# A change to a kernel

A Trainium2 kernel in Tile for eight cores. Each change is traced through the code before it is run; then its result is given, and at the end why.

## The inputs

From the reference program:

~~~python
D_MODEL = 1024
BATCH = 1
SEQ = 512
DEPTH = 2
MEM_LEN = 256
D_FF = 2816
FFN_RES = 0.5
EPS = 1e-6
MIX_W = D_MODEL
CONV_W = D_MODEL // 4
CONV_LEN = 3
HG_HEAD_DIM = 64
HG_W = 3 * D_MODEL // 8
HG_HEADS = HG_W // HG_HEAD_DIM
HG_EXP_CLIP = 80.0
RW_HEAD_DIM = 64
RW_W = MIX_W - CONV_W - HG_W
RW_HEADS = RW_W // RW_HEAD_DIM
RW_DECAY_RANK = 64
RW_A_RANK = 64
RW_G_RANK = 128
RW_PROJ = 3 * RW_W + RW_DECAY_RANK + RW_A_RANK + RW_G_RANK
RW_SPLITS = (RW_W, 2 * RW_W, 3 * RW_W, 3 * RW_W + RW_DECAY_RANK, 3 * RW_W + RW_DECAY_RANK + RW_A_RANK)
RW_DECAY_SCALE = 0.606531
RW_GN_EPS = 64e-5
CONV_PROJ = 3 * CONV_W
HG_PROJ = 4 * HG_W
IN_W = CONV_PROJ + HG_PROJ + RW_PROJ
CHUNK = 64
XA_HEADS = 4
XA_HEAD_DIM = D_MODEL // XA_HEADS
kernel_name = 'hybrid_conv_hgrn2_rwkv7_macaron_memxattn'
_drawn_inputs = setup_float32
def setup_float32(seed: int = 0) -> dict:
    key = jax.random.key(0)
    ks = iter(jax.random.split(key, 40))
    nrm = lambda shape, scale: jax.random.normal(next(ks), shape, jnp.float32) * scale
    gain = lambda shape: 1.0 + nrm(shape, 0.02)
    L, D = DEPTH, D_MODEL
    return {
        'x': nrm((BATCH, SEQ, D), 1.0),
        'mem': nrm((BATCH, MEM_LEN, D), 1.0),
        'ffn1_norm': gain((L, D)),
        'ffn1_w_in': nrm((L, D, 2 * D_FF), D ** -0.5),
        'ffn1_w_out': nrm((L, D_FF, D), D_FF ** -0.5),
        'mix_norm': gain((L, D)),
        'w_mix_in': nrm((L, D, IN_W), D ** -0.5),
        'w_mix_out': nrm((L, MIX_W, D), MIX_W ** -0.5),
        'conv_w': nrm((L, CONV_LEN, CONV_W), CONV_LEN ** -0.5),
        'conv_b': nrm((L, CONV_W), 0.02),
        'hgrn_lb_logits': nrm((L, HG_W), 0.1),
        'hgrn_norm': gain((L, HG_W)),
        'rwkv_mu': jax.random.uniform(next(ks), (L, RW_PROJ), jnp.float32),
        'rwkv_w0': nrm((L, RW_W), 0.5),
        'rwkv_w2': nrm((L, RW_DECAY_RANK, RW_W), RW_DECAY_RANK ** -0.5),
        'rwkv_a0': nrm((L, RW_W), 0.1),
        'rwkv_a2': nrm((L, RW_A_RANK, RW_W), RW_A_RANK ** -0.5),
        'rwkv_g2': nrm((L, RW_G_RANK, RW_W), RW_G_RANK ** -0.5),
        'rwkv_k_k': 0.85 + nrm((L, RW_W), 0.05),
        'rwkv_k_a': 1.0 + nrm((L, RW_W), 0.05),
        'rwkv_r_k': nrm((L, RW_HEADS, RW_HEAD_DIM), 0.1),
        'rwkv_ln_w': gain((L, RW_W)),
        'rwkv_ln_b': nrm((L, RW_W), 0.02),
        'xattn_norm': gain((L, D)),
        'mem_norm': gain((L, D)),
        'xattn_wq': nrm((L, D, D), D ** -0.5),
        'xattn_wkv': nrm((L, D, 2 * D), D ** -0.5),
        'xattn_wo': nrm((L, D, D), D ** -0.5),
        'ffn2_norm': gain((L, D)),
        'ffn2_w_in': nrm((L, D, 2 * D_FF), D ** -0.5),
        'ffn2_w_out': nrm((L, D_FF, D), D_FF ** -0.5),
        'final_norm': gain((D,)),
    }
def setup_float32(seed=0):
    import zlib
    import numpy as np
    out = dict(_drawn_inputs(seed))
    spreads = {}
    factors = {'ffn1_norm': 3.542,
     'conv_b': 4.554,
     'hgrn_lb_logits': 8.0,
     'hgrn_norm': 6.198,
     'rwkv_a0': 2.974,
     'rwkv_k_k': 8.0,
     'rwkv_ln_w': 7.092,
     'rwkv_ln_b': 6.776,
     'xattn_norm': 8.0,
     'mem_norm': 8.0,
     'ffn2_norm': 5.441,
     'final_norm': 2.901}
    for name, (base, spread) in spreads.items():
        noise = np.random.default_rng([zlib.crc32(name.encode()), seed]).standard_normal(out[name].shape)
        drawn = base * np.exp(spread * noise) if base else spread * noise
        out[name] = jnp.asarray(drawn.astype(out[name].dtype))
    for name, factor in factors.items():
        out[name] = (out[name] * factor).astype(out[name].dtype)
    return out
def setup_inputs():
    return {k: jnp.asarray(v).astype(jnp.bfloat16) for k, v in setup_float32(0).items()}
~~~

## The kernel

This version passes the check below. Parts that the changes do not touch are left out, as marked.

~~~python
import numpy as np
import ml_dtypes
import concourse.bass as bass
from concourse import mybir
F32 = mybir.dt.float32
BF = mybir.dt.bfloat16
F16 = mybir.dt.float16
AF = mybir.ActivationFunctionType
OP = mybir.AluOpType
AX = mybir.AxisListType
G8 = [list(range(8))]
ALL = ("core_a", "core_b", "hbm")
D, S, T, KT, FF, FFC = 1024, 512, 64, 8, 2816, 352
TH = T + 2
# ... lines 15 to 21 left out
def _constants():
    p = np.arange(128)
    t = np.arange(64)
    same = (p[:, None] // 64 == p[None, :] // 64).astype(np.float32)
# ... lines 26 to 43 left out
    for k, v in parts.items():
        offs[k] = (o, o + v.shape[1])
        o += v.shape[1]
        cols.append(v)
# ... lines 48 to 50 left out
    V, A, P, PE, SY = nc.vector, nc.scalar, nc.gpsimd, nc.tensor, nc.sync
# ... lines 52 to 54 left out
def _body(tc, nc, ins, outs, es):
    V, A, P, PE, SY = nc.vector, nc.scalar, nc.gpsimd, nc.tensor, nc.sync
    pool = es.enter_context(tc.sbuf_pool(name="sb", bufs=1))
    big = es.enter_context(tc.sbuf_pool(name="big", bufs=1))
# ... lines 59 to 63 left out
    def sb(shape, dt=BF, name=None, tag=None, bufs=1):
# ... lines 65 to 70 left out
    def sw_(shape, dt=F32, name=None, r=0):
        cnt[0] += 1
        n = 4 if dt == F32 else 2
        for d in shape[1:]:
            n *= d
        t = big.tile(list(shape), dt, name=f"{name}_{cnt[0]}", offset=bo[r])
        bo[r] += (n + 31) // 32 * 32
        assert bo[r] <= (REG[1], REG[2], BIG)[r], (r, name, bo)
        return t
    def at(shape, name, off, dt=F32):
        cnt[0] += 1
        return big.tile(list(shape), dt, name=f"{name}_{cnt[0]}", offset=off)
    def after(dma, inst):
        tc.add_manual_dep(dma.ins, inst.ins.name, mybir.DependencyInfo(mybir.DependencyClass.Sync, mybir.DependencyReason.DATA), reason="load window")
    class phase:
# ... lines 86 to 89 left out
        def __enter__(self):
            ps_ = [c.__enter__() for c in self.cm]
            cur.append(ps_[0])
            psp.append(dict(zip(self.keys, ps_[1:])))
# ... lines 94 to 105 left out
    def bc(ap, axis, n):
        a = ap.unsqueeze(axis)
        shape = list(a.shape)
        shape[axis] = n
        return a.to_broadcast(shape)
    def coll(pairs):
        with tc.collective(replica_groups=G8, shared_outs=[o for o, _, _, _ in pairs], sems=len(pairs)) as cc:
            incs = []
            for (o, i, kind, pat), sem in zip(pairs, cc.sems):
                incs.append(cc.remote_dma_broadcast_einops(o, i, remote_sem=sem, **{kind: pat}))
            for (o, i, kind, pat), sem, inc in zip(pairs, cc.sems, incs):
                cc.wait_inc(sem, inc, acquire=[o])
    class Coll:
# ... lines 119 to 122 left out
        def send(self, src, kind, pat):
            i = len(self.incs)
            self.incs.append(self.cc.remote_dma_broadcast_einops(self.dsts[i], src, remote_sem=self.cc.sems[i], **{kind: pat}))
# ... lines 126 to 146 left out
    idh = sb([128, 128], F16, name="idh")
    idh3 = sb([128, T], F16, name="idh3")[:]
# ... lines 149 to 185 left out
    for n, dt in [(n, F32) for n in ("sq", "bt", "kt")] + [(n, F16) for n in ("mak", "btm", "ktm", "vp", "A1", "A2", "hv", "kx", "g0", "g1", "g2", "Z0", "Z1", "TT0", "TT1", "NT")]:
        BDt[n] = sb([128, 3, 2, T], dt, name=f"BD{n}")
    KBb = [sb([128, 7, 2, T], F16, name=f"KB{i}") for i in range(3)]
# ... lines 189 to 193 left out
    def p3(n, l):
        return PR2[:, o2[n] + 3 * l:o2[n] + 3 * l + 3]
    hx = sb([128, KT, TH], F32, name="h")
    h = hx[:, :, 2:TH]
    def setup_consts():
        A.dma_start(out=C[:], in_=cdram[:, :])
# ... lines 200 to 202 left out
    def setup_zero():
        P.memset(w2p[:], 0.0)
        P.memset(a2p[:], 0.0)
        for n, dt in [(n, F32) for n in ("sq", "bt", "kt")] + [(n, F16) for n in ("mak", "btm", "ktm", "vp", "A1", "A2", "hv", "kx", "g0", "g1", "g2", "Z0", "Z1", "TT0", "TT1", "NT")]:
# ... lines 207 to 209 left out
    def setup_loads():
# ... lines 211 to 228 left out
        for n in ("hgrn_lb_logits", "hgrn_norm", "rwkv_k_k", "rwkv_k_a", "rwkv_ln_w", "rwkv_ln_b"):
# ... lines 230 to 232 left out
        SY.dma_start(out=st2[r:r + 6, :], in_=rows(ins["rwkv_r_k"][:, :, :].rearrange("l h d -> (l h d)"), "(j p) -> j p"))
        o2["rwkv_r_k"] = r
# ... lines 235 to 252 left out
    def setup_params(n1, n2):
# ... lines 254 to 262 left out
        P.tensor_scalar(omka[:], PR2[:, o2["rwkv_k_a"]:o2["rwkv_k_a"] + 6], -1.0, 1.0, OP.mult, OP.add)
        V.memset(rmask[:], 1.0)
        V.memset(rmask[:, :, 0:1], 0.0)
    def setup_lb():
        V.tensor_tensor(lbm[:], p3("hgrn_lb_logits", 0), p3("hgrn_lb_logits", 1), OP.max)
        P.tensor_tensor(lbe[:, 0:3], p3("hgrn_lb_logits", 0), lbm[:], OP.subtract)
        P.tensor_tensor(lbe[:, 3:6], p3("hgrn_lb_logits", 1), lbm[:], OP.subtract)
        A.activation(lbe[:], lbe[:], AF.Exp)
        P.tensor_tensor(lbm[:], lbe[:, 0:3], lbe[:, 3:6], OP.add)
    def setup_lb2():
        V.reciprocal(lbm[:], lbm[:])
        P.tensor_tensor(lb1[:], lbe[:, 3:6], lbm[:], OP.mult)
        V.tensor_scalar(lb1[:], lb1[:], 0.0, None, OP.max)
        P.tensor_scalar(oml[:], lb1[:], -1.0, 1.0, OP.mult, OP.add)
# ... lines 277 to 280 left out
    def parts(src, shape, hl, name):
        if not hl:
            t = sb(shape, F16, name=name)
# ... lines 284 to 286 left out
        A.copy(hi[:], src)
        V.tensor_tensor(lo[:], src, hi[:], OP.subtract)
        return [hi, lo]
    def sumsq(src, w, hl, tag):
        pn = ps([128, w])
        sq = sb([128, KT, w], F32 if hl else BF, name="nsq", tag=tag)
        A.activation(sq[:], src, AF.Square)
        sr = None
        if hl:
            sr = sb([128, w], F32, name=f"nsr{w}")
            V.tensor_reduce(sr[:], sq[:].rearrange("p k t -> p t k"), axis=AX.X, op=OP.add)
# ... lines 298 to 302 left out
    def rmsnorm(gain, dt=F16, tags=(None, None), src=None, w=T):
# ... lines 304 to 306 left out
        V.tensor_tensor(hg[:], src, bc(gain, 2, w), OP.mult)
# ... lines 308 to 310 left out
        V.tensor_tensor(u[:], hg[:], bc(sd[:], 1, KT), OP.mult)
        return [u]
    def rawnorm(gain, tags=(None, None), src=None, w=T):
# ... lines 314 to 316 left out
        for i in range(2):
            k_ = slice(4 * i, 4 * i + 4)
            V.tensor_tensor(hg[:, k_], src[:, k_], bc(gain[:, k_], 2, w), OP.mult)
            A.copy(u[0][:, k_], hg[:, k_])
# ... lines 321 to 332 left out
    class Norm:
        def __init__(self, gain, w=T, dt=F16, src=None, groups=4):
# ... lines 335 to 339 left out
        def piece(self, a, b):
            k_ = slice(a, b)
            A.activation(self.sq[:, k_], self.src[:, k_], AF.Square)
            V.tensor_tensor(self.hg[:, k_], self.src[:, k_], bc(self.gain[:, k_], 2, self.w), OP.mult)
        def add(self, a, b):
# ... lines 345 to 349 left out
        def out(self, a, b):
            V.tensor_tensor(self.u[:, a:b], self.hg[:, a:b], bc(self.sd[:], 1, b - a), OP.mult)
# ... lines 352 to 357 left out
    class Gather(Norm):
        def __init__(self, gain, halo=False):
            if not halo:
                X["x"] = pool.tile([128, 8448], F16, name="x8", tag="wq")
            dsts = [u.rearrange("p r k t -> p r (k t)") for u in xviews(T)[0]]
            if halo:
# ... lines 364 to 366 left out
                dsts.append(self.hal[:, 1:9].rearrange("p r k t -> p r (k t)"))
# ... lines 368 to 382 left out
    class Final(Norm):
        def __init__(self):
            self.fa = [pool.tile([128, 8, 256], BF, name=f"fa{i}", tag=("Wo", "wo")[i]) for i in range(2)]
            self.c = Coll([f[:] for f in self.fa], "gather")
            super().__init__(PR1[:, o1["final_norm"]:o1["final_norm"] + 8], dt=BF)
        def end(self):
            self.scale()
            fo = sb([128, 2, 256], name="fo")
            for i in range(2):
# ... lines 392 to 396 left out
                (A.copy, V.tensor_copy)[i](fo[:, i], pf[:])
# ... lines 398 to 403 left out
    class MixNorm(Norm):
        def __init__(self):
            super().__init__(g8("mix_norm", 1), w=TH, src=hx[:])
# ... lines 407 to 416 left out
    def ffn_first():
        wi = wis["ffn1", 0]
        Ub = pool.tile([128, 4, 8, 4, TH], BF, name="Ub", tag="wq")
        U = [[Ub[:, 2 * i + q, :, :, 0:T] for q in range(2)] for i in range(2)]
        R = [[Ub[:, 2 * i + q] for q in range(2)] for i in range(2)]
        with phase("ffn", {"ps": 6, "x": 2}), order("PE", "DVE", "Activation"):
# ... lines 423 to 467 left out
            P.tensor_copy(rbx[:], bc(ss[:], 2, 128))
# ... lines 469 to 476 left out
            rso = sb([128, 1, TH], F32, name="rso")
# ... lines 478 to 486 left out
            def gate_out(j, sg):
                cw = cws[j]
                V.tensor_tensor(sg[:cw, :], sg[:cw, :], pg[j][1][:cw, :], OP.mult)
                A.copy(hid[0][:cw, j, :], sg[:cw, :])
# ... lines 491 to 498 left out
            V.tensor_copy(rso[:, :, 2:TH], rsr[:, bass.ds(pid + 1, 1), :])
# ... lines 500 to 508 left out
            snd = [[sb([128, 8, 4, TH], BF, name=f"snd{2 * i + q}") for q in range(2)] for i in range(2)]
# ... lines 510 to 520 left out
            def out_send(m):
# ... lines 522 to 524 left out
                send(hi, po_, mm, TH, A.copy)
                V.tensor_tensor(lo[:, :, mm, 2:TH], po_, hi[:, :, mm, 2:TH], OP.subtract)
# ... lines 527 to 548 left out
            for i in range(2):
                pr = ps([128, 4, TH])
# ... lines 551 to 555 left out
                tmp = sb([128, 4, TH], F32, name="tmp")
                V.tensor_tensor(tmp[:], pr[:], rso[:].to_broadcast([128, 4, TH]), OP.mult)
                V.tensor_tensor(hx[:, 4 * i:4 * i + 4], hx[:, 4 * i:4 * i + 4], tmp[:], OP.add)
# ... lines 559 to 562 left out
    def ffn_(which, l, hooks, nxt):
        wi = wis[which, l]
        w = TH if which == "ffn1" else T
        hw = hx[:, :, TH - w:TH]
# ... lines 567 to 581 left out
        hid = sb([128, 3, 512], F16, name="hid")
        snd = [sb([128, 8, 2, w], F16, name=f"snd{i}") for i in range(4)]
# ... lines 584 to 603 left out
        for m in range(8):
            out_mm(m, (2,) if m < 2 else (0, 1, 2))
            i, mm = divmod(m, 2)
            send(snd[i], po[m][:].rearrange("p (s t) -> p s t", s=8), mm, w, A.copy if m % 2 else V.tensor_copy)
# ... lines 608 to 611 left out
        for i in range(4):
# ... lines 613 to 615 left out
            V.tensor_tensor(hw[:, 2 * i:2 * i + 2], hw[:, 2 * i:2 * i + 2], pr[:], OP.add)
            n.piece(2 * i, 2 * i + 2)
            if i:
                n.add(2 * i - 2, 2 * i)
        n.add(6, 8)
# ... lines 621 to 625 left out
    def kv_load():
# ... lines 627 to 631 left out
        for l in range(2):
            kv = ins["xattn_wkv"][l].rearrange("(k p) n -> p k n", p=128)
            for e in range(2):
                ds.append(SY.dma_start(out=w[l][:, :, e, :], in_=kv[:, :, bass.ds(pid * 128 + D * e, 128)]))
        kvw.extend([mi] + w + [m1[:, 2048:2560].bitcast(F32)])
    kvs = {}
    def kv_rows(a):
        mi = kvw[0]
        if not a:
            kb = kvs["kb"] = pool.tile([128, 8192], BF, name="kb", tag="Wo")
            kvs.update(kbv=[kb[:, 2048 * i:2048 * i + 2048].rearrange("p (k m) -> p k m", k=KT) for i in range(3)])
            kvs.update(pls=[kb[:, 6144:6912], kb[:, 6912:7424].bitcast(F16)], k32=kb[:, 7424:7936].bitcast(F32))
# ... lines 644 to 646 left out
        A.copy(kvs["kbv"][0][:, :, a * 128:a * 128 + 128], pm[:])
# ... lines 648 to 653 left out
    def kv_scales():
        mss, rrow = kvs["mss"], kvw[3]
        rb_ = kvs["k32"].rearrange("p (a b) -> p a b", a=2)
        V.tensor_copy(rb_, bc(mss[:], 2, 128))
        pR = ps([128, 2, 128])
        for a in range(2):
            PE.matmul(pR[:, a, :], lhsT=rb_[:, a, :], rhs=cf["ident"], start=True, stop=True)
        A.copy(rrow, pR[:].rearrange("p a m -> p (a m)"))
    def kv_gains(ks):
        kbv = kvs["kbv"]
        for l in range(2):
            gm = g8("mem_norm", l)
            for k in ks:
# ... lines 667 to 670 left out
                else:
                    P.tensor_scalar(w.bitcast(F16), w, gm[:, k:k + 1], None, OP.mult)
    def kv_mm(l, tag):
        kbv = kvs["kbv"]
        memT = kbv[0]
        W = [t.rearrange("p k (e n) -> p k e n", e=2) for t in kbv[1:3]] if l == 0 else [kvw[2].bitcast(F16)]
# ... lines 677 to 687 left out
    def kv_out(l, pk, pv):
        pls, k32, mss, rrow = kvs["pls"], kvs["k32"], kvs["mss"], kvw[3]
        pl = pls[l]
        if l == 0:
            V.tensor_tensor(k32, pk[:], rrow, OP.mult)
            A.copy(pl[:, 0:256], k32)
# ... lines 694 to 696 left out
        vo = (pl[:, 512:768].bitcast(F16) if l == 0 else pl[:, 256:512]).rearrange("p (a d) -> p a d", a=2)
        V.tensor_tensor(vo, pv[:], bc(mss[:], 2, 128), OP.mult)
    def kv_gather():
        for l in range(2):
            KV[l] = pool.tile([128, 8, 512 if l else 768], F16 if l else BF, name=f"KV{l}", tag=f"KV{l}")
# ... lines 702 to 719 left out
    def xattn_(l, wq, nxt):
        hl = l == 0
        wx = wxs[l]
        if hl:
# ... lines 724 to 732 left out
        if hl:
            qf = sb([128, 8, T], F32, name="qf", tag="nhg")
            V.tensor_tensor(qf[:], pq[:], bc(rs[:], 1, 8), OP.mult)
        qp = parts(qf[:] if hl else pq[:], [128, 8, T], hl, "qp")
        g = nxt()
        Pm = sb([64, 4, 256], F16, name="Pm")
# ... lines 739 to 741 left out
        terms = [(0, 0), (0, 1), (1, 0)] if hl else [(0, 0)]
        sc = []
        for hf in range(2):
# ... lines 745 to 751 left out
            sc.append(pS)
        for hh in range(4):
            A.activation(Pm[:, hh, :], sc[hh // 2][:64, hh % 2, :], AF.Exp, bias=nb[:, hh:hh + 1], scale=1.0 / 16.0, accum_out=sm[:, hh:hh + 1])
        PT = sb([128, 8, T], F16, name="PT")
        Pf = Pm[:].rearrange("p a b -> p (a b)")
        for hf in range(2):
# ... lines 758 to 760 left out
            pp = ps([128, 4, T], F16)
# ... lines 762 to 765 left out
        vo = KV[l][:, :, 512:768].bitcast(F16) if hl else KV[l][:, :, 256:512]
# ... lines 767 to 770 left out
        av = sb([128, 8, T], F16, name="av")
        A.copy(av[:], pav[:])
        ms = order("PE", "DVE", "Activation")
        ms.__enter__()
        for i in range(4):
# ... lines 776 to 779 left out
            V.tensor_tensor(h[:, 2 * i:2 * i + 2], h[:, 2 * i:2 * i + 2], po[:], OP.add)
            g.piece(2 * i, 2 * i + 2)
            if i:
                g.add(2 * i - 2, 2 * i)
        g.add(6, 8)
# ... lines 785 to 805 left out
        Wo = pool.tile([128, KT, D], BF, name="Wo", tag="Wo")
# ... lines 807 to 812 left out
    def mixer(l, Wo, hooks=()):
# ... lines 814 to 816 left out
    def mixer_(l, Wm, Wo, hooks):
        hl = l == 0
        rs, rsT = None, None
        if hl:
            u, rs, sr = rawnorm(g8("mix_norm", l), tags=("pfd", "pf"), src=hx[:], w=TH)
            prt = ps([128, 1])
            for a in range(2):
                PE.matmul(prt[64 * a:64 * a + 64], lhsT=sr[:, 2:TH], rhs=cf["ones"][:, 0:1], start=True, stop=True)
# ... lines 825 to 830 left out
        P3 = [128, 3, T]
        A3 = "p (a b) -> p a b"
        HALF = (slice(0, 64), slice(64, 128))
        def scaled(dst, src, w=T, eng=None):
            if hl:
                V.tensor_tensor(dst, src, bc(rs[:, TH - w:TH], 1, src.shape[1]), OP.mult)
            else:
                (eng or V.tensor_copy)(dst, src)
        YD = BF if hl else F16
        yp = [sb([128, KT, T], YD, name=f"yp{q}") for q in range(nu)]
        def put(ks, src):
            A.copy(yp[0][:, ks], src)
            if hl:
                V.tensor_tensor(yp[1][:, ks], src, yp[0][:, ks], OP.subtract)
        def flat(t, j):
            return t[:, j].rearrange("p a b -> p (a b)")
        def halves(dst, src, eng=A.copy, eng2=None):
            for a in range(2):
                ((eng2 or eng) if a else eng)(dst[HALF[a], :, a, :], src[HALF[a]])
        def proj(pt, i, c, w):
            r, o = wplace(c * 128)
            Wt = Wm[r][:, :, o:o + 128]
            def piece(ks):
                for k in ks:
                    for q in range(nu):
                        PE.matmul(pt[:, i, :], lhsT=Wt[:, k], rhs=u[q][:, k, TH - w:TH], start=(k == 0 and q == 0), stop=(k == KT - 1 and q == nu - 1))
            n = 4 * nu
            return [lambda ks=range(KT * a // nu, KT * (a + 1) // nu): piece(ks) for a in range(nu)]
        def projs(pt, tiles, w=T, i0=0):
# ... lines 860 to 868 left out
        def f32(shape, name, tag=None):
            return sb(shape, F32, name=name, tag=tag)
        def f16(shape, name, tag=None):
            return sb(shape, F16, name=name, tag=tag)
        if hl:
# ... lines 874 to 877 left out
        prw = f32([128, 11, TH], "prw")
        pf = f32([128, 11, T], "pf")
        pfd = f32([128, 11, T], "pfd")
        cur_, prev_ = prw[:, :, 2:TH], prw[:, :, 1:TH - 1]
        def shift(E, a, b):
            E.tensor_tensor(pfd[:, a:b], prev_[:, a:b], cur_[:, a:b], OP.subtract)
            E.tensor_tensor(pfd[:, a:b], pfd[:, a:b], bc(mu[:, a:b], 2, T), OP.mult)
            return E.tensor_tensor(pf[:, a:b], pfd[:, a:b], cur_[:, a:b], OP.add)
        kk_, rr_, vv_ = pf[:, 2:5, :], pf[:, 5:8, :], pf[:, 8:11, :]
        pA, pB = ps([128, 5, TH]), ps([128, 6, TH])
        run(projs(pA, [27, 28, 21, 22, 23], TH))
        scaled(prw[:, 0:2], pA[:, 0:2], TH)
# ... lines 890 to 894 left out
        V.tensor_scalar(win[:, 1, :], win[:, 1, :], 0.5, 0.5, OP.mult, OP.add)
        wp_ = parts(win[:], [128, 2, T], hl, "wain")
        scaled(prw[:, 2:5], pA[:, 2:5], TH)
        shift(V, 2, 5)
        run(projs(pB, [18, 19, 20, 24, 25, 26], TH))
        kk1 = f32(P3, "kk1")
        V.tensor_tensor(kk1[:], kk_, bc(p3("rwkv_k_k", l), 2, T), OP.mult)
        for a in range(2):
            P.tensor_tensor(BDt["sq"][HALF[a], :, a, :], kk1[HALF[a]], kk1[HALF[a]], OP.mult)
        if hl:
# ... lines 905 to 923 left out
        V.tensor_scalar(sw[:, 0:3], sw[:, 0:3], 0.5, 0.5, OP.mult, OP.add)
        a_ = sw[:, 3:6, :]
        cs = f32(P3, "cs")
        V.tensor_tensor_scan(cs[:].rearrange("p a b -> p (a b)"), rmask[:].rearrange("p a b -> p (a b)"), sw[:, 0:3, :].rearrange("p a b -> p (a b)"), 0.0, OP.mult, OP.add)
        EPx = f32([128, 3, 65], "EPx")
        P.memset(EPx[:, :, 0:1], 1.0)
        EN = f32(P3, "EN")
# ... lines 931 to 934 left out
        hvp = f16(P3, "hvp")
        wv_ = Wm[1][:, :, 384:768].rearrange("p k (j a e) -> p k j a e", j=3, a=2)
        def pv_piece(hh, ks):
            for k in ks:
                for q in range(nu):
                    PE.matmul(pV[HALF[hh], :, :], lhsT=u[q][:, k, 2:TH], rhs=wv_[:, k, :, hh, :], start=(k == 0 and q == 0), stop=(k == KT - 1 and q == nu - 1))
        def pv_end():
            if hl:
                A.activation(hvp[:], pV[:], AF.Copy, scale=rsT[:])
            else:
                A.copy(hvp[:], pV[:])
# ... lines 946 to 949 left out
        lf = sw_(P3, name="lf")
        e0 = bo[0]
        ex = sw_([128, 3, 3, T], name="ex")
        ln = sw_([128, 2, 3, T], name="ln")
        rinv = f32([128, 3], "rinv")
        nrinv = f32([128, 3], "nrinv")
        V.tensor_scalar(a_, a_, 0.5, 0.5, OP.mult, OP.add)
        ba = f32(P3, "ba")
        V.tensor_tensor(ba[:], kk1[:], a_, OP.mult)
        V.tensor_scalar(rinv[:], prv[:], 1e-24, None, OP.max)
        V.reciprocal(rinv[:], rinv[:])
        AR = f32([128, 3, 2, T], "AR")
        for a in range(2):
            V.tensor_tensor(BDt["bt"][HALF[a], :, a, :], ba[HALF[a]], EN[HALF[a]], OP.mult)
        V.tensor_tensor(AR[:, :, 0, :], kk1[:], EPx[:, :, 0:64], OP.mult)
        pv_piece(0, range(0, 4))
        scaled(ff_, pF[:], T)
# ... lines 967 to 972 left out
        for j in range(3):
            PE.matmul(pN[:, j], lhsT=flat(BDt["bt"], j), rhs=AR[:, j, 0], start=True, stop=True)
        dPC = sw_(P3, F32, "dPC")
        P.tensor_tensor(dPC[:], bc(cf["idp"], 1, 3), bc(PC, 2, T), OP.mult)
        sur = f32(P3, "sur")
        P.tensor_tensor(sur[:], bc(cn["su"], 1, 3), bc(rinv[:], 2, T), OP.mult)
        ka = f32(P3, "ka")
        P.tensor_tensor(ka[:], a_, bc(p3("rwkv_k_a", l), 2, T), OP.mult)
        P.tensor_tensor(ka[:], ka[:], bc(omka[:, 3 * l:3 * l + 3], 2, T), OP.add)
        k2 = f32(P3, "k2")
        P.tensor_tensor(k2[:], ka[:], kk_, OP.mult)
        for a in range(2):
            P.tensor_tensor(BDt["kt"][HALF[a], :, a, :], k2[HALF[a]], EN[HALF[a]], OP.mult)
        AR0h = f16(P3, "AR0h")
        P.tensor_copy(AR0h[:], AR[:, :, 0, :])
        V.tensor_scalar(nrinv[:], rinv[:], -1.0, None, OP.mult)
        scaled(prw[:, 5:11], pB[:], TH)
        if l == 1:
            xp = sw_([128, 3, 3, T], name="xp")
            V.tensor_scalar(ex[:, 1], ff_, -80.0, 40.0, OP.max, OP.add)
# ... lines 993 to 999 left out
        NT = f16(P3, "NT")
        V.tensor_tensor(NT[:], pN[:], sur[:], OP.mult)
        lev = cn["lev"].rearrange("p (n b) -> p n b", n=5)
        for a in range(2):
            V.tensor_tensor(BDt["TT1"][HALF[a], :, a, :], NT[HALF[a]], bc(cn["lev1"][HALF[a]], 1, 3), OP.mult)
# ... lines 1005 to 1010 left out
        (V.tensor_copy if hl else A.copy)(NTb[HALF[1], :, 1, :], NT[HALF[1]])
        Tp = f16(P3, "Tp0")
        V.tensor_copy(Tp[:], pT[:])
        TTp = f16(P3, "TTp0")
        V.tensor_tensor(TTp[:], NT[:], bc(cn["lev1"], 1, 3), OP.mult)
        V.tensor_tensor(TTp[:], TTp[:], bc(idh3, 1, 3), OP.add)
# ... lines 1017 to 1019 left out
        if l == 1:
            V.tensor_tensor(xp[:, 2], xp[:, 2], bc(lb1[:], 2, T), OP.mult)
            V.tensor_tensor(xp[:, 1], xp[:, 1], xp[:, 2], OP.add)
            V.tensor_scalar(xp[:, 0], xp[:, 0], 1.0, None, OP.add)
# ... lines 1024 to 1027 left out
        if hl:
            Wo = load_mo(0)
        rbm = f32(P3, "rbm", "sur")
        P.tensor_tensor(rbm[:], bc(cn["rb"], 1, 3), bc(rinv[:], 2, T), OP.mult)
        vvh = f16(P3, "vvh")
        P.tensor_copy(vvh[:], vv_)
        kf = f16(P3, "kf")
        P.tensor_scalar(kf[:], thf[:, 0:3], -0.5, 0.5, OP.mult, OP.add)
        if l == 1:
            P.tensor_tensor(kf[:], kf[:], bc(oml[:], 2, T), OP.mult)
        b = sw_(P3, name="b")
        bf_ = b[:].rearrange("p a b -> p (a b)")
        d0 = bo[0]
        DD = sw_([128, 8, 192], name="DD")
        EX = sw_([128, 8, 192], F16, name="EX")
        payh = f16([128, 196], "payh")
        kff = kf[:].rearrange("p a b -> p (a b)")
        def hg_lf():
            V.scalar_tensor_tensor(lf[:], ff_, 0.0, ln[:, 0], OP.min, OP.subtract)
            if l == 1:
                V.tensor_tensor(ln[:, 1], ln[:, 1], ex[:, 1], OP.subtract)
                V.tensor_tensor(lf[:], lf[:], ln[:, 1], OP.add)
        def hg_scan():
            V.tensor_tensor_scan(bf_, rmask[:].rearrange("p a b -> p (a b)"), lf[:].rearrange("p a b -> p (a b)"), 0.0, OP.mult, OP.add)
            P.tensor_tensor(DD[:, 6].rearrange(A3, a=3), b[:, :, 63:64].to_broadcast(P3), b[:], OP.subtract)
        def dd(i, n):
            bv = bf_.rearrange("p (q m) -> p q m", m=2 * n)
            dv = DD[:, i].rearrange("p (q m) -> p q m", m=2 * n)
# ... lines 1056 to 1058 left out
        def hg_exp():
            A.activation(EX[:, 6], DD[:, 6], AF.Exp)
            A.activation(DD[:, 7], bf_, AF.Exp)
            P.memset(payh[:, 195:196], 0.0)
            P.tensor_tensor(EX[:, 6], EX[:, 6], kff, OP.mult)
            P.tensor_copy(payh[:, 192:195], DD[:, 7].rearrange(A3, a=3)[:, :, 63])
        pkx = []
        def hg_kx():
            pk_ = ps(P3, tag="h")
            pkx.append(pk_)
            for j in range(3):
                for a in range(2):
                    PE.matmul(pk_[HALF[a], j, :], lhsT=EX[:, 6, j * 64:(j + 1) * 64], rhs=idh[:, 64 * a:64 * a + 64], start=True, stop=True)
            halves(BDt["kx"], pk_)
        def hg_state():
# ... lines 1074 to 1076 left out
            A.copy(payh[:, 0:192].rearrange(A3, a=3), pHh[:])
        avm = f16([128, 2, 3, T], "avm")
        atm, vp = avm[:, 0], avm[:, 1]
        btm = sw_(P3, F16, "btm")
        wp = sw_(P3, F16, "wp")
        mrk = sw_(P3, F16, "mrk", r=1)
        def op_at():
# ... lines 1084 to 1090 left out
            A.copy(avm[:], pat_[:])
            halves(BDt["vp"], vp, P.tensor_copy)
        def op_bt():
            V.tensor_tensor(btm[:], pbt[:], bc(nrinv[:], 2, T), OP.mult)
# ... lines 1095 to 1097 left out
        def r_mul():
            V.tensor_tensor(pfd[:, 5:8], pfd[:, 5:8], bc(mu[:, 5:8], 2, T), OP.mult)
        def r_add():
            V.tensor_tensor(pf[:, 5:8], pfd[:, 5:8], cur_[:, 5:8], OP.add)
        def op_ar():
            V.tensor_tensor(AR[:, :, 1, :], rr_, EPx[:, :, 1:65], OP.mult)
        pM2 = ps(P3)
        def op_m():
            for j in range(3):
                PE.matmul(pM2[:, j], lhsT=flat(BDt["kt"], j), rhs=AR[:, j, 0], start=True, stop=True)
        def op_mak():
            for a in range(2):
                V.tensor_tensor(BDt["mak"][HALF[a], :, a, :], pM2[HALF[a]], bc(cn["su"][HALF[a]], 1, 3), OP.mult)
# ... lines 1111 to 1115 left out
        def op_w():
# ... lines 1117 to 1119 left out
            A.copy(wp[:], pw[:])
# ... lines 1121 to 1125 left out
        qh = f16(P3, "qh")
        qf = qh[:].rearrange("p a b -> p (a b)")
        def q_piece(i, ks):
            for k in ks:
                for q in range(nu):
                    PE.matmul(pC[:, i, :], lhsT=Wm[2][:, k, (6 + i) * 128:(7 + i) * 128], rhs=u[q][:, k, 2:TH], start=(k == 0 and q == 0), stop=(k == KT - 1 and q == nu - 1))
        def q_end():
            scaled(qs, pC[:], T, A.copy)
            A.activation(thf[:, 3:6], qs, AF.Tanh, scale=0.5)
            V.scalar_tensor_tensor(qh[:], thf[:, 3:6], 1.0, qs, OP.add, OP.mult)
        w_ = 4 // nu
        g = [lambda i=i, a=a: q_piece(i, range(a, a + w_)) for i in range(3) for a in range(0, KT, w_)]
        g = [g[len(g) * i // 8:len(g) * (i + 1) // 8] for i in range(8)]
        pvl = [lambda a=a: pv_piece(1, range(a, a + 2)) for a in (0, 2, 4, 6)]
        dds = [lambda i=i: dd(i, 1 << i) for i in range(6)]
        slots = [[pvl[0], op_bt], [op_m, pvl[1]], [pvl[2], op_mak, hg_lf], [pvl[3], pv_end, op_at],
                 g[0] + g[1] + [hg_scan], [op_kt, hg_exp], g[2] + [op_w], g[3] + g[4] + [r_sub] + dds,
                 g[5] + [hg_kx, r_mul], g[6] + g[7] + [r_add]]
        late = [hg_state]
        for n in range(5):
            pZ = ps(P3, tag="t")
            for j in range(3):
                PE.matmul(pZ[:, j], lhsT=flat(NTb, j), rhs=Tp[:, j], start=True, stop=True)
            zb_ = BDt[f"Z{n % 2}"]
            Z = f16(P3, f"Zp{n % 2}")
            V.tensor_tensor(Z[:], pZ[:], bc(lev[:, n], 1, 3), OP.mult)
            halves(zb_, Z, *((A.copy,) if n < 4 else (A.copy, V.tensor_copy)))
            run(slots[2 * n])
            if n < 4:
                pT = ps(P3, tag="t")
                for j in range(3):
                    PE.matmul(pT[:, j], lhsT=idh[:], rhs=Tp[:, j], start=True, stop=False)
                    PE.matmul(pT[:, j], lhsT=flat(tb, j), rhs=Z[:, j], start=False, stop=True)
                Tp = f16(P3, f"Tp{(n + 1) % 2}")
                V.tensor_copy(Tp[:], pT[:])
            pTT = ps(P3, tag="t")
            for j in range(3):
                PE.matmul(pTT[:, j], lhsT=idh[:], rhs=TTp[:, j], start=True, stop=False)
                PE.matmul(pTT[:, j], lhsT=flat(zb_, j), rhs=TTp[:, j], start=False, stop=True)
            tb = BDt[f"TT{(n + 1) % 2}"]
            V.tensor_copy(tb[HALF[0], :, 0, :], pTT[HALF[0]])
            A.copy(tb[HALF[1], :, 1, :], pTT[HALF[1]])
            if n < 4:
                TTp = f16(P3, f"TTp{(n + 1) % 2}")
                A.copy(TTp[:], pTT[:])
            run(slots[2 * n + 1])
            if n == 2:
                allh = sw_([128, 8, 196], F16, name="allh", r=1)
                allp = sw_([128, 8, 384], F16, name="allp", r=1)
                cc = Coll([allh[:], allp[:]], "states")
        pa1, pa2 = ps(P3, tag="t"), ps(P3, tag="t")
        for j in range(3):
            PE.matmul(pa1[:, j], lhsT=flat(tb, j), rhs=atm[:, j], start=True, stop=True)
        for j in range(3):
            PE.matmul(pa2[:, j], lhsT=flat(tb, j), rhs=wp[:, j], start=True, stop=True)
        halves(BDt["A1"], pa1, V.tensor_copy, A.copy)
        A2 = sw_(P3, F16, "A2")
        V.tensor_copy(A2[:], pa2[:])
        run(late)
        pay = sw_([128, 384], F16, "pay", r=1)
        pG, pH = ps(P3, tag="t"), ps(P3, tag="t")
        for j in range(3):
            PE.matmul(pG[:, j], lhsT=flat(BDt["A1"], j), rhs=btm[:, j], start=True, stop=True)
        for j in range(3):
            PE.matmul(pH[:, j], lhsT=flat(BDt["btm"], j), rhs=A2[:, j], start=True, stop=False)
            PE.matmul(pH[:, j], lhsT=flat(BDt["ktm"], j), rhs=vp[:, j], start=False, stop=True)
        V.tensor_tensor(pay[:, 0:192].rearrange(A3, a=3), pG[:], dPC[:], OP.add)
        A.copy(pay[:, 192:384].rearrange(A3, a=3), pH[:])
        cc.send(payh[:], "repeat", AGP)
        cc.send(pay[:], "repeat", AGP)
        cc.close()
        q_end()
        pD = ps([128, 5, T])
        d_ = projs(pD, [15, 16, 17, 0, 1])
        def take(fs, n):
            for _ in range(min(len(fs), (n * nu + 1) // 2)):
                fs.pop(0)()
        take(d_, 5)
        op_ar()
        halves(BDt["A2"], A2, V.tensor_copy, A.copy)
        pM1 = ps(P3, tag="t")
        for j in range(3):
            PE.matmul(pM1[:, j], lhsT=flat(BDt["bt"], j), rhs=AR[:, j, 1], start=True, stop=True)
        pM3 = ps(P3, tag="t")
# ... lines 1210 to 1221 stand in the diff
        for j in range(3):
            small(pgg[:, j, :], g2s[:, l, j * 128:(j + 1) * 128], 1)
        A.copy(gg[:], pgg[:])
        pR = ps(P3, tag="t")
        for j in range(3):
            PE.matmul(pR[:, j], lhsT=flat(BDt["A1"], j), rhs=mrb[:, j], start=True, stop=True)
        Rh = sw_(P3, F16, "Rh", r=1)
        pYl = ps(P3, tag="y")
# ... lines 1230 to 1236 stand in the diff
        c_ = projs(pB2, [2, 3, 4, 5], TH)
        gD = f32([128, 5, T], "gD", "pfd")
        thg = f32(P3, "thg", "olc")
        gh = f32(P3, "gh")
        cb_ = gD[:, 3:5]
        def att_k(j):
            for a in range(2):
                s = HALF[a]
                V.tensor_tensor(KBb[j][s, 0:6, a, :], EX[s, 0:6, j * 64:(j + 1) * 64], bc(kf[s, j, :], 1, 6), OP.mult)
        def att(j):
            pat = ps([128, 7, T])
            for i in range(7):
                PE.matmul(pat[:, i], lhsT=KBb[j][:, i].rearrange("p a b -> p (a b)"), rhs=QX[:, i, j * 64:(j + 1) * 64] if i < 6 else qh[:, j, :], start=True, stop=True)
            return pat
        def att_m(pat):
            attm = sb([128, 7, T], F16, name="attm", bufs=2)
            V.tensor_tensor(attm[:], pat[:], hgm, OP.mult)
            return attm
        def att_o(j, attm):
# ... lines 1256 to 1275 stand in the diff
        cb = PR2[:, o2["conv_b"] + 2 * l:o2["conv_b"] + 2 * l + 2]
        zc = sw_([128, 2, T], name="zc", r=1)
        zt = sw_([128, 2, T], name="zt", r=1)
        hist = at([128, 8, 3, T], "hist", e0, F16)
        hgst = at([128, 8, 3, T], "hgst", d0)
        hg2 = f32([128, T], "hg2")
        P.memset(hist[:, 0], 0.0)
# ... lines 1283 to 1289 stand in the diff
            A.copy(gbs[c - 1][HALF[0], :, 0, :], gsrc[HALF[0]])
            (P.tensor_copy if c < 4 else A.copy)(gbs[c - 1][HALF[1], :, 1, :], gsrc[HALF[1]])
        def rec(c):
            pS = ps(P3, tag="t")
            for j in range(3):
                PE.matmul(pS[:, j], lhsT=flat(gbs[c - 1], j), rhs=hist[:, c, j], start=True, stop=True)
            return pS
        def rec_add(c, pS):
            return V.tensor_tensor(hist[:, c + 1], pS[:], allp[:, c, 192:384].rearrange(A3, a=3), OP.add)
        def hg_v(c):
            for j in range(2):
                V.scalar_tensor_tensor(hgst[:, c + 1, j], hgst[:, c, j], decs[:, c, j:j + 1], allh[:, c, 64 * j:64 * j + 64], OP.mult, OP.add)
        def hg_p(c):
            P.tensor_scalar(hg2[:], hgst[:, c, 2], decs[:, c, 2:3], None, OP.mult)
            P.tensor_tensor(hgst[:, c + 1, 2], hg2[:], allh[:, c, 128:192], OP.add)
        def conv(c):
            for j in range(2):
                V.scalar_tensor_tensor(zt[:, j], zb[:, j, c:c + 64], cw[:, c, j:j + 1], zt[:, j], OP.mult, OP.add)
        bon = f32(P3, "bon", "EN")
        for c in (1, 2, 3):
            gb(c)
# ... lines 1311 to 1334 stand in the diff
        rec_add(4, pS)
        pS = rec(5)
# ... lines 1337 to 1354 stand in the diff
        S0, H0 = BDt["mak"], BDt["kx"]
        po = ps([128, KT, T])
        def out_mm(ks, ms_=range(KT)):
            for m in ms_:
                for k in ks:
                    for q in range(nu):
                        PE.matmul(po[:, m, :], lhsT=Wo[:, k, m * 128:(m + 1) * 128], rhs=yp[q][:, k, :], start=(k == 0 and m == 0 and q == 0), stop=(k == 4 and m == 7 and q == nu - 1), skip_group_check=True)
        def means(sq, tag):
            pm = ps([64, 3, 2], tag=tag)
            for j in range(3):
                PE.matmul(pm[:, j], lhsT=sq[:, j], rhs=cn["mean"][:, 0:128:64], start=True, stop=True)
            return pm
        def spread(r, tag):
            pr = ps(P3, tag=tag)
            for j in range(3):
                for a in range(2):
                    PE.matmul(pr[HALF[a], j], lhsT=r[:, j, a:a + 1].to_broadcast([64, 64]), rhs=cf["ident"][0:64, 0:64], start=True, stop=True)
            return pr
        state(S0, hist, (A.copy, V.tensor_copy))
        pat2 = att(2)
        for j in range(3):
            PE.matmul(pYl[:, j], lhsT=flat(S0, j), rhs=Rh[:, j], start=False, stop=(j == 2), skip_group_check=True)
# ... lines 1377 to 1402 stand in the diff
        osq = sb(P3, BF, name="osq")
        A.activation(osq[:], pO[:], AF.Square)
        if hl:
            V.tensor_tensor(yp[1][:, 5:8], yl[:], yp[0][:, 5:8], OP.subtract)
        conv(1)
        conv(2)
        V.tensor_tensor(zc[:], zt[:], cb_, OP.mult)
        put(slice(0, 2), zc[:])
        pq_ = means(osq, "h")
        ors = sb([64, 3, 2], F32, name="ors")
        A.activation(ors[:], pq_[:], AF.Sqrt, bias=eps6[0:64, 0:1], scale=0.25)
# ... lines 1414 to 1421 stand in the diff
        put(slice(2, 5), ol[:])
        out_mm(range(5, 8))
        for i in range(2):
            out_mm(range(2, 5), range(4 * i, 4 * i + 4))
            V.tensor_tensor(h[:, 4 * i:4 * i + 4], h[:, 4 * i:4 * i + 4], po[:, 4 * i:4 * i + 4], OP.add)
        ms.__exit__(None, None, None)
    Wos, wqs, wxs = {}, {}, {}
    ffn_first()
    dbg("h1", h)
    Wos[0] = None
    for l in range(2):
        def w_shift(i, l=l):
            if l == 0:
                wqs[0] = load_xq(0, i)
        def w_late(i, l=l):
            wis["ffn2", l] = load_wi("ffn2", l, i)
            wos["ffn2", l] = load_wo("ffn2", l, i)
        def w_ffn2(i):
            load_wm(1, WSEG[7:], i)
        def w_in(i):
            wis["ffn1", 1] = load_wi("ffn1", 1, n=2, old=wis["ffn2", 0])
        def w_ffn1(i):
            wos["ffn1", 1] = load_wo("ffn1", 1, i)
            Wos[1] = load_mo(1, i)
        def w_sum1(i):
            wqs[1] = load_xq(1, i)
        mixer(l, Wos[l], {"shift": w_shift, "late": w_late})
        dbg(f"h2_{l}", h)
        wxs[l] = load_xo(l)
        if l == 0:
            load_wm(1, WSEG[:7])
        xattn(l, wqs[l], lambda: Gather(g8("ffn2_norm", l)))
        dbg(f"h3_{l}", h)
        if l == 0:
            ffn("ffn2", 0, {"u": w_ffn2, "in": w_in}, lambda: Gather(g8("ffn1_norm", 1), True))
            dbg("h4_0", h)
            ffn("ffn1", 1, {"u": w_ffn1, "sum": w_sum1}, MixNorm)
            dbg("h5", h)
        else:
            ffn("ffn2", 1, {}, Final)
    dbg("h4_1", h)
~~~

## The check

Each version is built for the chip and then run in the instruction-level simulator with its race detector on. The run must end, and the outputs must be finite and agree with the reference within bounds. A version can fail by a data race, a semaphore race, a deadlock, NaN or inf, wrong values, a read of memory that it has not written, or a refusal by the build. The simulator fills memory that was never written with NaN and refuses most reads of bytes that still belong to an earlier tile. Tile gives a tile its slot at its first write; tiles of one tag take their slots in the order in which the code first writes them, while other ready work may be reordered; a deadlock over slots is found when the kernel is built.

## Change 1, to the kernel above

~~~diff
--- before.py
+++ after.py
@@ -1210,12 +1210,17 @@
         for j in range(3):
             PE.matmul(pM3[:, j], lhsT=flat(BDt["kt"], j), rhs=AR[:, j, 1], start=True, stop=True)
         kb_copy()
+        Q7 = f16(P3, "Q7")
+        P.tensor_tensor(Q7[:].rearrange("p a b -> p (a b)"), DD[:, 7], qf, OP.mult)
         for g in range(2):
             A.activation(EX[:, 3 * g:3 * g + 3], DD[:, 3 * g:3 * g + 3], AF.Exp)
         if hl:
             setup_lb()
         mrb = sw_(P3, F16, "mrb", r=1)
+        QX = sw_([128, 6, 192], F16, "QX")
+        V.tensor_tensor(QX[:, 0:3], EX[:, 0:3], bc(qf, 1, 3), OP.mult)
         V.tensor_tensor(mrb[:], pM1[:], rbm[:], OP.mult)
+        V.tensor_tensor(QX[:, 3:6], EX[:, 3:6], bc(qf, 1, 3), OP.mult)
         V.tensor_tensor(mrk[:], pM3[:], bc(cn["rk"], 1, 3), OP.mult)
         gg = f32(P3, "gg")
         pgg = ps(P3)
@@ -1230,7 +1235,6 @@
         for j in range(3):
             PE.matmul(pYl[:, j], lhsT=flat(BDt["A2"], j), rhs=mrb[:, j], start=(j == 0), stop=False, skip_group_check=True)
             PE.matmul(pYl[:, j], lhsT=flat(BDt["vp"], j), rhs=mrk[:, j], start=False, stop=False, skip_group_check=True)
-        QX = sw_([128, 6, 192], F16, "QX")
         hgm = cn["hg"].rearrange("p (n t) -> p n t", n=7)
         pO = ps(P3, tag="h")
         pB2 = ps([128, 4, TH], tag="h")
@@ -1256,20 +1260,10 @@
             for i in range(7):
                 PE.matmul(pO[:, j], lhsT=flat(BDt["hv"], j), rhs=attm[:, i], start=(j == 0 and i == 0), stop=False, skip_group_check=True)
         rkb = f32(P3, "rkb", "ba")
-        P.tensor_tensor(rkb[:], rr_, k2[:], OP.mult)
-        P.tensor_tensor(rkb[:], rkb[:], bc(p3("rwkv_r_k", l), 2, T), OP.mult)
-        for g in range(2):
-            V.tensor_tensor(QX[:, 3 * g:3 * g + 3], EX[:, 3 * g:3 * g + 3], bc(qf, 1, 3), OP.mult)
         take(d_, 2)
         att_k(0)
-        V.tensor_tensor(Rh[:], pR[:], AR[:, :, 1, :], OP.add)
         lw = f32(P3, "lw", "ka")
-        P.tensor_tensor(lw[:], gg[:], bc(p3("rwkv_ln_w", l), 2, T), OP.mult)
-        if hl:
-            setup_lb2()
         pats = [att(0)]
-        Q7 = f16(P3, "Q7")
-        P.tensor_tensor(Q7[:].rearrange("p a b -> p (a b)"), DD[:, 7], qf, OP.mult)
         cz = f32([128, 4, TH], "cz", "prw")
         zb = f32([128, 2, TH], "zb")
         cw = PR2[:, o2["conv_w"] + 6 * l:o2["conv_w"] + 6 * l + 6].rearrange("p (c j) -> p c j", c=3)
@@ -1283,7 +1277,6 @@
         P.memset(hgst[:, 0], 0.0)
         decs = f32([128, 8, 3], "decs")
         gbs = [BDt[n] for n in ("g0", "g1", "g2", "Z0", "Z1", "TT0")]
-        V.tensor_copy(decs[:], allh[:, :, 192:195])
         V.tensor_copy(hist[:, 1], allp[:, 0, 192:384].rearrange(A3, a=3))
         def gb(c):
             gsrc = allp[:, c, 0:192].rearrange(A3, a=3)
@@ -1311,24 +1304,32 @@
         A.copy(hgst[:, 1], allh[:, 0, 0:192].rearrange(A3, a=3))
         for c in (4, 5, 6):
             gb(c)
-        hg_p(1)
-        hg_p(2)
+        V.tensor_copy(decs[:], allh[:, :, 192:195])
+        for c in (1, 2, 3):
+            hg_p(c)
+        P.tensor_tensor(rkb[:], rr_, k2[:], OP.mult)
+        P.tensor_tensor(rkb[:], rkb[:], bc(p3("rwkv_r_k", l), 2, T), OP.mult)
+        P.tensor_tensor(lw[:], gg[:], bc(p3("rwkv_ln_w", l), 2, T), OP.mult)
+        for c in (4, 5, 6):
+            hg_p(c)
         pS = rec(1)
         take(d_, 1)
-        att_k(1)
+        take(c_, 1)
+        V.tensor_tensor(Rh[:], pR[:], AR[:, :, 1, :], OP.add)
         hooks["shift"](rec_add(1, pS))
         pS = rec(2)
-        pats.append(att(1))
         take(d_, 1)
-        am0 = att_m(pats[0])
+        take(c_, 1)
+        att_k(1)
         rec_add(2, pS)
         pS = rec(3)
         run(d_)
-        att_o(0, am0)
-        hg_v(1)
+        pats.append(att(1))
+        am0 = att_m(pats[0])
         hooks["late"](rec_add(3, pS))
         pS = rec(4)
-        take(c_, 2)
+        take(c_, 1)
+        att_o(0, am0)
         scaled(gD[:], pD[:], T, A.copy)
         A.activation(thg[:], gD[:, 0:3, :], AF.Tanh, scale=0.5)
         preload_sqrt(thg[:, 0, 0:1])
@@ -1337,18 +1338,14 @@
         pb = ps(P3)
         PE.matmul(pb[:], lhsT=cf["same"], rhs=rkb[:], start=True, stop=True)
         take(c_, 1)
-        am1 = att_m(pats[1])
+        att_k(2)
         rec_add(5, pS)
         pS = rec(6)
-        att_o(1, am1)
         take(c_, 2)
-        att_k(2)
+        am1 = att_m(pats[1])
         rec_add(6, pS)
-        V.tensor_tensor(bon[:], pb[:], vv_, OP.mult)
-        P.tensor_tensor(bon[:], bon[:], bc(p3("rwkv_ln_b", l), 2, T), OP.add)
-        P.tensor_tensor(bon[:], bon[:], gg[:], OP.mult)
-        for c in (3, 4, 5, 6):
-            hg_p(c)
+        if hl:
+            setup_lb2()
         def state(dst, src, engs):
             for a in range(2):
                 engs[a](dst[HALF[a], :, a, :], src[HALF[a], bass.ds(pid, 1)].rearrange("p c a b -> p (c a) b"))
@@ -1377,26 +1374,31 @@
         ysq = sb(P3, BF, name="ysq")
         A.activation(ysq[:], pYl[:], AF.Square)
         run(c_)
-        hg_v(2)
-        am2 = att_m(pat2)
+        att_o(1, am1)
+        V.tensor_tensor(bon[:], pb[:], vv_, OP.mult)
+        P.tensor_tensor(bon[:], bon[:], bc(p3("rwkv_ln_b", l), 2, T), OP.add)
+        P.tensor_tensor(bon[:], bon[:], gg[:], OP.mult)
+        hg_v(1)
         V.tensor_tensor(lw[:], pYl[:], lw[:], OP.mult)
         pvv = means(ysq, "t")
-        scaled(cz[:], pB2[:], TH, A.copy)
-        P.tensor_tensor(zb[:], cz[:, 0:2], cz[:, 2:4], OP.mult)
+        am2 = att_m(pat2)
         yrs = sb([64, 3, 2], F32, name="yrs")
         A.activation(yrs[:], pvv[:], AF.Sqrt, bias=eps6[0:64, 1:2])
         V.reciprocal(yrs[:], yrs[:])
+        pyr = spread(yrs, "t")
+        scaled(cz[:], pB2[:], TH, A.copy)
+        P.tensor_tensor(zb[:], cz[:, 0:2], cz[:, 2:4], OP.mult)
+        hg_v(2)
+        att_o(2, am2)
+        yl = f32(P3, "yl", "kk1")
+        V.tensor_tensor(yl[:], lw[:], pyr[:], OP.mult)
+        hg_v(3)
+        V.tensor_tensor(yl[:], yl[:], bon[:], OP.add)
+        A.copy(yp[0][:, 5:8], yl[:])
         for j in range(2):
             A.activation(zt[:, j], zb[:, j, 0:64], AF.Identity, bias=cb[:, j:j + 1], scale=cw[:, 0, j:j + 1])
-        pyr = spread(yrs, "t")
-        att_o(2, am2)
-        for c in (3, 4, 5):
+        for c in (4, 5, 6):
             hg_v(c)
-        yl = f32(P3, "yl", "kk1")
-        V.tensor_tensor(yl[:], lw[:], pyr[:], OP.mult)
-        V.tensor_tensor(yl[:], yl[:], bon[:], OP.add)
-        A.copy(yp[0][:, 5:8], yl[:])
-        hg_v(6)
         state(H0, hgst, (A.copy, V.tensor_copy))
         for j in range(3):
             PE.matmul(pO[:, j], lhsT=flat(H0, j), rhs=Q7[:, j, :], start=False, stop=(j == 2), skip_group_check=True)
@@ -1414,8 +1416,8 @@
         V.reciprocal(ors[:], ors[:])
         V.scalar_tensor_tensor(gh[:], thg[:], 1.0, gD[:, 0:3, :], OP.add, OP.mult)
         P.tensor_tensor(gh[:], gh[:], bc(hnh[:, 3 * l:3 * l + 3], 2, T), OP.mult)
+        por = spread(ors, "t")
         out_mm(range(0, 2))
-        por = spread(ors, "t")
         ol = f32(P3, "ol", "olc")
         V.tensor_tensor(ol[:], pO[:], gh[:], OP.mult)
         V.tensor_tensor(ol[:], ol[:], por[:], OP.mult)
~~~

### Trace

1. Hunks in order.
 - 1a: `Q7` (pool tile, F16) and its Pool multiply move up to just after `kb_copy()`. `QX = sw_([128, 6, 192], F16, "QX")` moves up, and its two products are split around the `mrb` product.
 - 1b: the old `QX` allocation is dropped.
 - 1c: `rkb`, the `QX` loop, `Rh`, `lw`, `setup_lb2` and `Q7` leave their old places.
 - 1d: the `decs` copy moves below all `gb(c)`.
 - 1e: the `hg_p` calls are regrouped around `rkb` and `lw`. In the `rec` chain `Rh`, `att_k`, `att`, `att_m`, `att_o`, `take(c_, ..)` and `hg_v(1)` are shifted.
 - 1f: `att_k(2)`, `am1`, `setup_lb2`, `bon`, and `hg_p(3..6)` move.
 - 1g: in the tail `att_o(1)`, `bon`, `hg_v`, `cz`, `zt`, `yl` and `att_o(2)` are reordered.
 - 1h: `por` precedes `out_mm(range(0, 2))`.

2. Does moving `QX` change its offset? `sw_` with `r=0` advances `bo[0]`. Between the new and old places the printed `sw_` allocation is `Rh` (r=1), and `gg` is a pool tile. No r=0 allocation lies between, so `QX` keeps its start and its 6·192·2 = 2304 bytes. `mrb` and `Rh` keep their r=1 order. Accesses crossed by the earlier first write include `small(pgg...)`, `gg`, `pR` and the `pYl` matmuls, which read `g2s`, `mrb`, `mrk`, and BD tiles. `mrb`, `mrk` and `Rh` sit in region 1. Nothing in region 0 after its own end is printed as live there.

3. Are the `QX` inputs ready? `qf` is a view of `qh`, written in `q_end()`, which is called before `pD`. `EX[:, 0:6]` is written by the two `A.activation(EX[:, 3 * g:3 * g + 3], ...)` directly above the first product. F16 by F16 into F16 on VectorE, all SBUF, is legal. First reader: `att(0)`, later. Closed.

4. Does `Q7` read `DD[:, 7]` in time? It is written in `hg_exp` by `A.activation(DD[:, 7], bf_, AF.Exp)`, inside the slots. `hgst = at([128, 8, 3, T], "hgst", d0)` is 8·3·64·4 = 6144 bytes, exactly over `DD` (8·192·4). Its first write is `P.memset(hgst[:, 0], 0.0)`, after both the exponentials and `Q7`. The move only puts the last `DD` read further from that overwrite. `hist` at `e0` is 3072 bytes over `ex` and half of `ln`, both last read before; untouched.

5. Is `decs` written before its readers? `hg_p(1)` reads `decs[:, 1, 2:3]`; `V.tensor_copy(decs[:], allh[:, :, 192:195])` stands just above `for c in (1, 2, 3)`. The first `hg_v` comes far later. `hgst[:, 1]` comes from `A.copy(hgst[:, 1], allh[:, 0, 0:192]...)`, still above. Running `hg_p`: c=1 writes `hgst[:, 2, 2]`, c=3 writes slot 4, then c=4 reads slot 4, and c=6 writes slot 7. Running `hg_v`: 1, 2, 3, then `for c in (4, 5, 6)`, each reading the slot the former wrote. All end before `state(H0, hgst, ...)`. No c is skipped or doubled.

6. Tag "t": does `pR`, now held across `rec(1)`, starve a slot? `pR` is read by `Rh`, now after `rec(1)` has written `pS`. With two slots, `pM1` is released by `mrb` and `pM3` by `mrk`; `pR` and `pS(1)` then fill both. `rec(2)` needs one back: `Rh` and `rec_add(1, pS)` both stand before it, and `Rh` depends only on `pR` and `AR`. Even with one slot `rec(1)` would wait for `Rh`, which sits ahead of `rec_add(1)` on VectorE and needs nothing from `rec(1)`. No cycle. `Rh` is first read in the `S0` matmuls, after.

7. Default tag: live tiles. At the new `att(1)`, `pD` and `pats[0]` are live, as before; `am0` next frees `pats[0]` and needs only `pats[0]`. `scaled(gD[:], pD[:], ...)` frees `pD` before `pb`. Then `pats[1]` and `pb` are live; `am1` frees `pats[1]` before `att(2)`. `pb` now lives past `att(2)`, because `bon` moved below it: two live. Both `bon` and `am2` precede the first `out_mm`, so `po` finds room. The peak does not exceed the earlier one of `pD`, `pats[0]`, `pats[1]`.

8. Tag "h": `pB2` is now first written by `take(c_, 1)` before `pO`'s first write in `att_o(0, am0)`. Is this a swap that can block? Both were simultaneously live already, so two slots are present; the order of taking them is immaterial. `pq_ = means(osq, "h")` needs `pB2` back, and `scaled(cz[:], pB2[:], ...)` stands before it. The bank-wide clear by `start=True` is safe: `pB2` (4·66·4 = 1056 bytes) and `pO` have separate banks, and the `c_` pieces finish one column tile before the next starts. The PSUM page of the Trainium skill limits that clear to one bank.

9. Are all pieces issued? `take` runs `(n * nu + 1) // 2`. For nu=1: c_ has 4; takes are 1, 1, 1, 1, then `take(c_, 2)` finds 0, `run(c_)` has none. For nu=2: 8 pieces, 1+1+1+1+2, and `run(c_)` does 2. `d_` takes are unchanged. `cz` is read after `run(c_)` in both cases.

10. `attm` has `bufs=2`. `am0`, `am1`, then `am2` takes the slot freed by `att_o(0, am0)`, placed after `rec(4)`; `att_o(1, am1)` also precedes `am2`. `att_o(0)` keeps the only `start`, and stays first on `pO`; `H0` with `stop` stays last. `att_k(1)` precedes `att(1)`, and `att_k(2)` precedes `att(2)`; each has its own `KBb[j]`.

11. Pool tags with later first writes: `rkb` ("ba"), `lw` ("ka"), `bon` ("EN"), `cz` ("prw"). Their predecessors were last read earlier (`EN` in the `kt` products, `prw` in `r_add`). `rkb` reads `rr_`, part of `pf`; no printed tile takes "pf" before that. `rkb` precedes `pb`; `lw` on Pool precedes `V.tensor_tensor(lw[:], pYl[:], lw[:], OP.mult)`. `gg` is written by `A.copy(gg[:], pgg[:])` before both.

12. Tail cycles? VectorE: `bon`, `hg_v(1)`, `lw`, `am2`, reciprocal, `cz` (hl), `hg_v(2)`, `yl`. TensorE: `att_o(1)`, `pvv`, `pyr`, `att_o(2)`. `pyr` waits on the reciprocal, which waits on `yrs`, from `pvv`; `am2` waits on `att(2)`, earlier on TensorE. `yl`'s add waits for Pool's `bon`, whose inputs are earlier. `pvv` is released by the `yrs` activation before `pyr`. `zt` is written after `zb` and before `conv(1)`. `yp[0][:, 5:8]` is written before the `yp[1]` subtraction. Straight chain.

13. `por` earlier: `ors` is reciprocated above; tag "t" was released by `yl`. It does not need `out_mm(range(0, 2))`, nor the reverse. `setup_lb2` still follows `setup_lb`, and `lb1`/`oml` are used only at `l == 1`. Lines 277 to 280, right after it, are left out; likewise the phase's tag counts.

14. Weighing: the riskiest changes are the longer `pR` and `pb` lifetimes in PSUM, closed by `Rh` standing before `rec(2)` and `am1` before `att(2)`. No read lost its writer, and no arithmetic changed. The forecast is a pass, with residual doubt over unseen slot counts.

Verdict before the run: it passes the check (chance of passing: 89 in 100).

### Result

The version passed the check.

## Why change 1 passed

A near version deadlocked:

~~~text
concourse.bass_interp.DeadlockException: Deadlock detected!
Tile Wc1_2110 (needed by I-2116, InstDMACopy from kernel.py::802) is waiting for a slot of tag 'offset=34816 bytes=24576 bufs=1 align_bytes=32' of pool 'big' (bufs=1); all of that tag's slots are held by Wc0_321.
Tile wx_2103 (needed by I-2104, InstDMACopy from kernel.py::715) is waiting for a slot of tag 'Wo' of pool 'sb' (bufs=1); all of that tag's slots are held by Wo_1200.
Tile hgst_227_1662 (needed by I-1665, InstMemset from kernel.py::1279) is waiting for a slot of tag 'offset=6144 bytes=6144 bufs=1 align_bytes=32' of pool 'big' (bufs=1); all of that tag's slots are held by DD_153_1212.
[cut]
~~~

From that version to this one:

~~~diff
--- before.py
+++ after.py
@@ -1211,4 +1211,6 @@
             PE.matmul(pM3[:, j], lhsT=flat(BDt["kt"], j), rhs=AR[:, j, 1], start=True, stop=True)
         kb_copy()
+        Q7 = f16(P3, "Q7")
+        P.tensor_tensor(Q7[:].rearrange("p a b -> p (a b)"), DD[:, 7], qf, OP.mult)
         for g in range(2):
             A.activation(EX[:, 3 * g:3 * g + 3], DD[:, 3 * g:3 * g + 3], AF.Exp)
@@ -1259,12 +1261,8 @@
                 PE.matmul(pO[:, j], lhsT=flat(BDt["hv"], j), rhs=attm[:, i], start=(j == 0 and i == 0), stop=False, skip_group_check=True)
         rkb = f32(P3, "rkb", "ba")
-        P.tensor_tensor(rkb[:], rr_, k2[:], OP.mult)
-        P.tensor_tensor(rkb[:], rkb[:], bc(p3("rwkv_r_k", l), 2, T), OP.mult)
         take(d_, 2)
         att_k(0)
         lw = f32(P3, "lw", "ka")
-        P.tensor_tensor(lw[:], gg[:], bc(p3("rwkv_ln_w", l), 2, T), OP.mult)
         pats = [att(0)]
-        Q7 = f16(P3, "Q7")
         cz = f32([128, 4, TH], "cz", "prw")
         zb = f32([128, 2, TH], "zb")
@@ -1310,5 +1308,7 @@
         for c in (1, 2, 3):
             hg_p(c)
-        P.tensor_tensor(Q7[:].rearrange("p a b -> p (a b)"), DD[:, 7], qf, OP.mult)
+        P.tensor_tensor(rkb[:], rr_, k2[:], OP.mult)
+        P.tensor_tensor(rkb[:], rkb[:], bc(p3("rwkv_r_k", l), 2, T), OP.mult)
+        P.tensor_tensor(lw[:], gg[:], bc(p3("rwkv_ln_w", l), 2, T), OP.mult)
         for c in (4, 5, 6):
             hg_p(c)
~~~

The place where the near version broke is the memory that `DD` and `hgst` share. `hgst = at([128, 8, 3, T], "hgst", d0)` starts where `DD` starts, and both hold 6144 bytes per partition. `hgst` gets its slot at its first write, `P.memset(hgst[:, 0], 0.0)`, and only once every reader of `DD` is done.

The last readers of `DD` are the two `EX[:, 3 * g:3 * g + 3]` activations and the `Q7` multiply on `DD[:, 7]`. In the passing version all three are written right after `kb_copy()`, ahead of that memset, and need nothing from `hgst`. The line that keeps it right is `P.tensor_tensor(Q7[:].rearrange("p a b -> p (a b)"), DD[:, 7], qf, OP.mult)` in its new place.

The near version had that line between the `hg_p(1..3)` and `hg_p(4..6)` loops. The memset then waits for `DD`, whose last reader stands behind the memset and behind `hg_p` calls that write `hgst` themselves, all on Pool, whose order the mixer fixes with `order("PE", "DVE", "Activation", "Pool")`, so that reader cannot run first. The message names this pair: `hgst_227_1662`, needed by the `InstMemset` I-1665, waits on a slot held by `DD_153_1212`. The `Wc1` and `wx` waits in it are likely followers: later loads held up behind the same stop. That build gave no program.

On a chip. No chip run of this version is shown, and a pass in the simulator leaves that open.

The trace in hindsight. The forecast was right. Step 4 decided it: it found `hgst` exactly over `DD`, counted 6144 bytes for each, and placed the `Q7` read before the memset; the near version's message confirms both the overlap and the danger. 

Step 11 is false in "No printed tile takes "pf" before that": `u, rs, sr = rawnorm(g8("mix_norm", l), tags=("pfd", "pf"), ...)` passes that tag earlier; what holds is that no printed tile takes it between `pf` and `rkb`.

Steps 6, 7 and 8 rest on slot counts of the phase that are left out; the pass settles that no slot deadlock arises there. Step 13 names left-out lines right after `setup_lb2`; the pass settles them for the checker.

To carry over. When a kernel places one tile at another's offset and a change moves readers of the older tile on the engine that makes the newer tile's first write, with that engine's order fixed (here Pool), check that each of them is written before the newer tile's first write and needs nothing from the newer tile.
